# A change to a kernel

A Trainium2 kernel in raw Bass. Each change is traced through the code before it is run; then its result is given, and at the end why.

## The inputs

From the reference program:

~~~python
D_MODEL = 1024
BATCH = 1
SEQ = 1024
DEPTH = 1
N_MEM = 256
MLSTM_HEADS = 4
MLSTM_HEAD_DIM = D_MODEL // 8
SB_HEADS = 4
SB_HEAD_DIM = D_MODEL // 16
MEM_HEADS = 4
MEM_HEAD_DIM = D_MODEL // 16
D_MLSTM = MLSTM_HEADS * MLSTM_HEAD_DIM
D_SB = SB_HEADS * SB_HEAD_DIM
D_MEMX = MEM_HEADS * MEM_HEAD_DIM
D_MIX = D_MLSTM + D_SB + D_MEMX
CONV_WIDTH = 4
CHUNK = 128
Q_BLOCK = 128
EPS = 1e-6
SPLIT_SIZES = (D_MLSTM,) * 5 + (MLSTM_HEADS, MLSTM_HEADS) + (D_SB,) * 4 + (D_MEMX,) * 2
D_IN = sum(SPLIT_SIZES)
kernel_name = "hybrid_mlstm_stickbreak_memxattn_layer"
_drawn_inputs = setup_inputs
def setup_inputs(seed: int = 0) -> dict:
    key = jax.random.key(seed)
    ks = jax.random.split(key, 16)
    f32 = jnp.float32
    nrm = lambda k, s: jax.random.normal(k, s, f32)
    return {
        "x": nrm(ks[0], (BATCH, SEQ, D_MODEL)),
        "mem": nrm(ks[1], (BATCH, N_MEM, D_MODEL)),
        "g_pre": 1.0 + 0.05 * nrm(ks[2], (D_MODEL,)),
        "w_in": nrm(ks[3], (D_MODEL, D_IN)) * D_MODEL ** -0.5,
        "conv_w": nrm(ks[4], (CONV_WIDTH, 2 * D_MLSTM)) * CONV_WIDTH ** -0.5,
        "conv_b": 0.01 * nrm(ks[5], (2 * D_MLSTM,)),
        "i_bias": 0.1 * nrm(ks[6], (MLSTM_HEADS,)),
        "f_bias": jnp.linspace(3.0, 6.0, MLSTM_HEADS, dtype=f32) + 0.1 * nrm(ks[7], (MLSTM_HEADS,)),
        "g_mlstm_head": 1.0 + 0.05 * nrm(ks[8], (D_MLSTM,)),
        "g_sb_head": 1.0 + 0.05 * nrm(ks[9], (D_SB,)),
        "g_mem_head": 1.0 + 0.05 * nrm(ks[10], (D_MEMX,)),
        "g_mem": 1.0 + 0.05 * nrm(ks[11], (D_MODEL,)),
        "w_mem_kv": nrm(ks[12], (D_MODEL, 2 * D_MEMX)) * D_MODEL ** -0.5,
        "w_out": nrm(ks[13], (D_MIX, D_MODEL)) * D_MIX ** -0.5,
        "g_post": 1.0 + 0.05 * nrm(ks[14], (D_MODEL,)),
    }
def setup_inputs(seed=0):
    import zlib
    import numpy as np
    out = dict(_drawn_inputs(seed))
    spreads = {}
    factors = {'conv_b': 21.575,
     'i_bias': 200.0,
     'g_mlstm_head': 15.199,
     'g_sb_head': 4.649,
     'g_mem_head': 4.639,
     'g_mem': 3.259}
    for name, (base, spread) in spreads.items():
        noise = np.random.default_rng([zlib.crc32(name.encode()), seed]).standard_normal(out[name].shape)
        drawn = base * np.exp(spread * noise) if base else spread * noise
        out[name] = __import__('jax').numpy.asarray(drawn.astype(out[name].dtype))
    for name, factor in factors.items():
        out[name] = (out[name] * factor).astype(out[name].dtype)
    return out
~~~

## The kernel

This version passes the check below. Parts that the changes do not touch are left out, as marked.

~~~python
from contextlib import ExitStack
import concourse.bass as bass
from concourse import mybir
ALU = mybir.AluOpType
ACT = mybir.ActivationFunctionType
AX_X = mybir.AxisListType.X
F32 = mybir.dt.float32
F32R = mybir.dt.float32r
BF16 = mybir.dt.bfloat16
P = 128
S = 1024
D = 1024
KT = D // P
NT = S // P
HALF = 512
NM = 256
H = 4
DH = 128
DA = 64
# ... lines 20 to 25 left out
PT_CW, PT_CB, PT_GPRE, PT_GMEM, PT_GM, PT_GS, PT_GC, N_PT = 0, 32, 40, 48, 56, 60, 62, 64
T_KS, T_VS, T_ZS, T_SB, T_CONV, T_VM, T_OUT, T_END = 4, 8, 10, 12, 24, 32, 36, 44
G_KS, G_VS, G_ZS, G_SB, G_CONV, G_VM, G_END = 4, 12, 20, 24, 48, 64, 80
CR = 4
PARTS = 4
ROUNDS = NT // 2
def after(reg, k):
    return reg + (k + 1 + CR)
# ... lines 34 to 51 left out
def hybrid_layer(nc, x, mem, g_pre, w_in, conv_w, conv_b, i_bias, f_bias, g_mlstm_head, g_sb_head,
# ... lines 53 to 60 left out
    with ExitStack() as ctx:
        def sem(name):
            return ctx.enter_context(nc.semaphore(name))
# ... lines 64 to 70 left out
        def place(reg, name, shape, dt=F32):
            n = size[dt]
            for d in shape[1:]:
                n *= d
            t = nc.alloc_sbuf_tensor_at(name, shape, dt, offset=reg["at"])
            reg["at"] += -(-n // 64) * 64
            assert reg["at"] <= reg["end"], name
            return t
# ... lines 79 to 88 left out
        r_c = {"at": at["next"], "end": nc.sbuf_top}
# ... lines 90 to 92 left out
        yg = place(r_yg, "yg", [P, KT, S])
        xr = place(again(r_yg, b_yg), "xr", [P, NT, D])
        qkm = place(r_qk, "qkm", [P, KT, S])
        q = again(r_qk, b_qk)
        mt_hi = place(q, "mt_hi", [P, KT, NM], F32R)
        mt_lo = place(q, "mt_lo", [P, KT, NM], F32R)
        q = again(r_qk, b_qk)
# ... lines 100 to 105 stand in the diff
        gpost = place(q, "gpost", [P, D])
        sq_out = place(q, "sq_out", [P, D])
# ... lines 108 to 110 left out
        mraw = place(q, "mraw", [P, 2, D])
        q = again(r_vm, b_vm)
        row_a = place(q, "row_a", [H, NT, P])
        row_m = place(q, "row_m", [H, NT, P])
        row_b = place(q, "row_b", [H, NT, P])
        row_d = place(q, "row_d", [H, NT, P])
# ... lines 117 to 120 left out
        cb = place(q, "cb", [P, 2, S + 3])
        sg = place(q, "sg", [P, 2, S])
        wraw = place(r_w, "wraw", [P, KT, 264])
        whi = place(r_w, "whi", [P, KT, 264], F32R)
        wlo = place(r_w, "wlo", [P, KT, 264], F32R)
# ... lines 126 to 131 left out
        ts = place(q, "ts", [P, 2, HALF])
# ... lines 133 to 136 left out
        pct = place(q, "pct", [P, 2 * HALF])
        sqc = place(q, "sqc", [P, 2 * H, DA])
        hnc = place(q, "hnc", [P, 2 * H, DA])
        qcz = place(q, "qcz", [P, H, P])
# ... lines 141 to 153 stand in the diff
        cst = place(q, "cst", [P, H, VW])
        hnm = place(q, "hnm", [P, 2, H, P])
        ident = place(r_c, "ident", [P, P])
        identb = place(r_c, "identb", [P, P], BF16)
# ... lines 158 to 160 left out
        pt = place(r_c, "pt", [P, N_PT])
        ifb = place(r_c, "ifb", [H, 2])
        gt = place(r_c, "gt", [P, NT, 2 * H])
        ks = place(r_c, "ks", [P, 2 * H])
        ones = place(r_c, "ones", [P, 1, 1])
        own = place(r_c, "own", [P, 2])
        epsc = place(r_c, "epsc", [P, 1])
# ... lines 168 to 170 left out
        bl_ = place(r_c, "bl", [H, NT])
# ... lines 172 to 174 left out
        cols = place(r_c, "cols", [P, 3, NT * H])
# ... lines 176 to 178 left out
        r8 = place(r_c, "r8", [P, 2 * H])
# ... lines 180 to 183 left out
        den = place(r_c, "den", [P, H])
        r4 = place(r_c, "r4", [P, H])
        ss4 = place(r_c, "ss4", [P, H])
        u4 = place(r_c, "u4", [P, H])
# ... lines 188 to 199 stand in the diff
        w_hi, w_lo = sem("w_hi"), sem("w_lo")
        gw_hi, gw_lo = sem("gw_hi"), sem("gw_lo")
# ... lines 202 to 208 left out
        pj_free = [sem("pj_free0"), sem("pj_free1")]
# ... lines 210 to 212 left out
        ct_done, ct_free = sem("ct_done"), sem("ct_free")
        s_rows = sem("s_rows")
        s_dec = sem("s_dec")
        zs_sig, zs_gate = sem("zs_sig"), sem("zs_gate")
# ... lines 217 to 220 left out
        gs_ready, ts_free = sem("gs_ready"), sem("ts_free")
        cv_first, cv_sum, cv_sig, cv_out = sem("cv_first"), sem("cv_sum"), sem("cv_sig"), sem("cv_out")
# ... lines 223 to 225 left out
        yt_done, y_done = sem("yt_done"), sem("y_done")
# ... lines 227 to 229 left out
        d_ready, st_done, kt_done = sem("d_ready"), sem("st_done"), sem("kt_done")
        sd_ready, kw_ready, n_done, kv_done = sem("sd_ready"), sem("kw_ready"), sem("n_done"), sem("kv_done")
# ... lines 232 to 242 stand in the diff
            "pe": (z_ready, t_ready, av_done, sc_done, pt2_done, oc_done, yt_done, st_done, kt_done, n_done,
                   kv_done, ym_done, yo_done),
            "act": (sg_ready, kp_ready, gs_ready, p_ready, pa_ev, sqc_ready, rsc_ready, d_ready, kw_ready, ns_ready,
                    sqm_ready, rsm_ready, y_hi, rso_ready, cv_first, cv_sig),
# ... lines 247 to 250 left out
        def start(eng, name):
            for s_ in starts_at_cr[name]:
                eng.sem_inc(s_, CR)
        class Chain:
# ... lines 255 to 260 left out
            def loop(self, it, per, first=0):
                self.n -= first * per
                self.it, self.per, self.base = it, per, self.n
            def end(self, end):
                assert self.n - self.base == self.per
                self.n, self.it = self.base + self.per * end, None
        block = ctx.enter_context(nc.Block())
        @block.sync
        def _(sp):
# ... lines 270 to 272 left out
            x3 = x[0].rearrange("(t p) d -> p t d", p=P)
            def raw(n, slot, src):
# ... lines 275 to 281 stand in the diff
                if n != CW * KT:
                    src = src.rearrange("(c p) -> c p", p=P)
                sp.dma_start(prow[row:row + n, :], src).then_inc(s_par, 16)
                row += n
            for i, src in enumerate((i_bias, f_bias)):
                sp.dma_start(ifb[:, i:i + 1], src.rearrange("(h o) -> h o", o=1)).then_inc(s_par, 16)
            for n in range(2):
                sp.dma_start(wraw[:, :, P * n:P * n + P], w_mem3[:, :, P * n:P * n + P]).then_inc(s_raw[n], 16)
            for i in range(4):
                sp.dma_start(xr[:, 2 * i:2 * i + 2, :], x3[:, 2 * i:2 * i + 2, :]).then_inc(s_x[i], 16)
            sp.dma_start(wraw[:, :, 256:264], w_in3[:, :, C_IF:C_IF + 8]).then_inc(s_gw, 16)
# ... lines 293 to 328 left out
            for a in range(2):
                raw(T_OUT + NT - 2 + a, a, w_out3[:, :, D - 256 + P * a:D - 256 + P * a + P])
            sp.wait_ge(st_done, after(0, NT - 1))
            sp.wait_ge(k_staged, after(0, NT - 1))
            sp.wait_ge(q_scaled, after(0, NT - 1))
# ... lines 334 to 348 stand in the diff
            chain = Chain(pool, self_pool)
            pool.memset(identb[:, :], 0.0)
# ... lines 351 to 368 left out
            def low(n, slot, dst=None, col=None):
                pool.wait_ge(w_hi, n + 1)
                raw = wraw[:, :, P * slot:P * slot + P]
                if dst is None:
                    hi, lo = whi[:, :, P * slot:P * slot + P], wlo[:, :, P * slot:P * slot + P]
# ... lines 374 to 385 stand in the diff
                pool.wait_ge(pj_free[half], G_VS // 2)
            with pool.Fori(0, 2) as hp:
                for what, j, part in order:
                    if what == "scores" and j % 2 == 0:
                        i = j // 2
                        pool.wait_ge(z_ready, after(hp * 16, 2 * i - 3))
                        pool.tensor_tensor(qz[:, i % 2, :, :],
                                           qk_s[:, bass.ds(hp * S + i * P, P)].unsqueeze(1).broadcast_to([P, 2, P]),
                                           own[:, :].unsqueeze(2).broadcast_to([P, 2, P]), ALU.mult).then_inc(q_staged, 1)
                    if what == "proj" and j % 2 == 1 and part == PARTS - 1:
                        low(T_SB + hp * 6 + j // 2, (j // 2) % 2)
            with pool.Fori(0, 4) as it:
                for a in range(2):
                    low(T_CONV + it * 2 + a, a)
# ... lines 400 to 408 stand in the diff
                    c = pool.tensor_tensor(qcz[:, 2 * m:2 * m + 2, :],
                                           q_c[:, m, P * b:P * b + P].unsqueeze(1).broadcast_to([P, 2, P]),
# ... lines 411 to 421 stand in the diff
                pool.wait_ge(kt_done, after(c0, a - 2))
                pool.tensor_tensor(kst[:, b, :, :], qkm[:, H:2 * H, tok],
                                   ones[:, :, :].broadcast_to([P, H, P]), ALU.mult).then_inc(k_staged, 1)
                pool.wait_ge(s_nm[b], c0 * 8 + 16 * (a // 2 + 1))
                pool.tensor_tensor(dm[:, b, :, :], dm[:, b, :, :],
                                   maskd[:, :].unsqueeze(1).broadcast_to([P, H, P]), ALU.add).then_inc(nm_masked, 1)
                pool.wait_ge(s_iw[b], c0 * 8 + 16 * (a // 2 + 1))
                pool.wait_ge(n_done, after(c0, a - 2))
                pool.tensor_tensor(qs2[:, b, :, :], qkm[:, 0:H, tok], iwb[:, b, :, :], ALU.mult).then_inc(q_scaled, 1)
# ... lines 431 to 434 left out
            with pool.Fori(0, ROUNDS - 1) as it:
                for a in range(2):
                    stage(it * 2, a + 2)
# ... lines 438 to 448 stand in the diff
            WEIGHTS_STAY = [(0, i, k) for k in range(KT) for i in range(2)] + [(1, 0, k) for k in range(KT)]
            WEIGHTS_MOVE = [(i, 0, k) for k in range(KT) for i in range(2)] + [(0, 1, k) for k in range(KT)]
            def product(dst, stat, move, passes, lo, first=0, end=3 * KT, before=None):
                for n in range(first, end):
                    i, j, k = passes[n]
                    if n == LOW and lo is not None:
                        pe.wait_ge(w_lo, lo)
# ... lines 456 to 461 left out
            def feature_group(slot, half, lo, part=None, b=None, before=None):
                size = 3 * KT // PARTS
                first, end = (0, 3 * KT) if part is None else (size * part, size * (part + 1))
# ... lines 465 to 582 left out
            def v_group(n):
                if n % NT == 0:
                    pe.wait_ge(w_hi, T_VM + 2 * (n // NT) + 2)
                pe.wait_ge(pj_free[n % 2], G_VM // 2 + n // 2)
                token_group(n % NT, n % 2, 256, T_VM + 2 * (n // NT) + 2).then_inc(pj_done, 1)
            def turn_out(b):
                pe.wait_ge(hn_ready, after(0, b))
                pe.wait_ge(y_done, after(0, b - 1))
                for m in range(4):
                    last = pe.transpose(bank(7, P, P * m), hnc[:, 2 * m:2 * m + 2, :].rearrange("p a b -> p (a b)"),
                                        ident[:, :])
                last.then_inc(yt_done, 1)
# ... lines 595 to 599 left out
                                     start=True, stop=True)
                last.then_inc(sc_done, 1)
# ... lines 602 to 609 stand in the diff
                for m in range(2 * H):
                    last = pe.transpose(bank(4 + m // 4, P, P * (m % 4)), pc[:, m // 2, P * (m % 2):P * (m % 2) + P],
                                        ident[:, :])
# ... lines 613 to 619 stand in the diff
                for h in range(H):
# ... lines 621 to 624 left out
            for half in range(2):
                pe.wait_ge(pj_free[half], G_END // 2)
# ... lines 627 to 678 left out
            def output(reg, a, half):
                y = (y_first[0][:, :, :], y_first[1][:, :, :]) if a == 0 else (whi[:, :, P:2 * P], wlo[:, :, P:2 * P])
                return product(bank(2 * a + half), lambda i, k: y[i][:, k, :],
                               lambda j, k: htp[j][:, k, HALF * half:HALF * half + HALF], WEIGHTS_MOVE,
                               T_OUT + 4 * half + 4 if isinstance(reg, int) and reg == 0 else None)
            pe.wait_ge(y_lo, after(0, 0))
            pe.wait_ge(w_hi, T_OUT + 4)
            output(0, 0, 0)
            m_turn(NT - 2, 1)
            pe.wait_ge(w_hi, T_END)
            output(0, 0, 1).then_inc(yo_done, 1)
            pe.wait_ge(y_lo, after(0, 1))
            pe.wait_ge(ygm_done, after(0, NT - 1))
            output(0, 1, 0)
            output(0, 1, 1).then_inc(yo_done, 1)
            with pe.Fori(1, ROUNDS) as it:
# ... lines 695 to 701 stand in the diff
            start(act, "act")
            chain = Chain(act, self_act)
            def func(dst, src, f, **kw):
                return act.activation(dst, src, f, **kw)
            act.preload_act_table_set("natural_log_exp_and_others")
            act.wait_ge(c_ready, 1)
            def high(n, slot, half_n, freed, col=None):
                act.wait_ge(s_raw[slot], half_n * 16 + 16)
# ... lines 710 to 722 stand in the diff
            act.wait_ge(pt_done, 1)
            func(pt[:, :], bank(7, N_PT), ACT.Copy).then_inc(pt_ready, 1)
            def split_high(n, dst, width, g):
                act.wait_ge(tr_done, n + 1)
                func(dst, bank(2 + n % 6, width), ACT.Copy, scale=g).then_inc(hi_done, 1)
            act.wait_ge(pt_ready, 1)
            for k in range(KT):
                split_high(k, mt_hi[:, k, :], NM, pt[:, PT_GMEM + k:PT_GMEM + k + 1])
# ... lines 731 to 751 stand in the diff
                     ).then_inc(pj_free[b], 1)
            sb_copy(G_KS, 0, 0, 0)
            x_high(1)
# ... lines 755 to 766 stand in the diff
            flat = lambda r: r[:, :, :].rearrange("h c t -> h (c t)")
            func(flat(row_a), ps[0:H, 2 * HALF:4 * HALF], ACT.Identity, bias=ifb[:, 0:1]).then_inc(row_act, 1)
            func(flat(row_m), ps[0:H, 4 * HALF:6 * HALF], ACT.Identity, bias=ifb[:, 1:2]).then_inc(row_act, 1)
            act.wait_ge(row_dve, 1)
            func(flat(row_b), flat(row_b), ACT.Exp, scale=-1.0).then_inc(row_act, 1)
# ... lines 772 to 794 stand in the diff
                          allow_slow_non_contiguous=True).then_inc(s_dec, 16)
            with act.Fori(0, 2) as hp:
                for what, j, part in order:
                    if what == "scores":
# ... lines 799 to 805 left out
                        func(keep[:, hh, 0:n], z, ACT.Sigmoid, scale=-(DA ** -0.5)).then_inc(kp_ready, 1)
                        func(beta[:, hh, 0:n], z, ACT.Sigmoid, scale=DA ** -0.5).then_inc(sg_ready, 1)
                    if what == "proj" and part == PARTS - 1:
                        tile, half = j // 2, j % 2
                        act.wait_ge(pj_done, hp * 12 + (G_SB + j + 1))
                        tok = slice(HALF * half, HALF * half + HALF)
                        ygf = yg[:, :, :].rearrange("p m t -> p (m t)")
                        if tile < 2:
                            func(ygf[:, bass.ds(hp * (2 * S) + (tile * S + half * HALF), HALF)], bank(half), ACT.Sigmoid
                                 ).then_inc(pj_free[half], 1)
                        elif tile < 4:
                            act.wait_ge(ts_free, after(hp * 4, j - 4 - 2))
                            func(ts[:, half, :], bank(half), ACT.Sigmoid).then_inc(gs_ready, 1)
                        elif tile == 4:
                            func(ygf[:, bass.ds(hp * S + (6 * S + half * HALF), HALF)], bank(half), ACT.Sigmoid
# ... lines 821 to 826 stand in the diff
                    m = it * 2 + a
                    for half in range(2):
                        act.wait_ge(pj_done, it * 4 + (G_CONV + 2 * a + half + 1))
# ... lines 830 to 841 stand in the diff
                    func(sg[:, a, :], qk, ACT.Sigmoid).then_inc(cv_sig, 1)
            act.preload_act_table_set("natural_log_exp_and_others")
            def probabilities(b):
                act.wait_ge(mx_ready, after(0, b))
                act.wait_ge(pt2_done, after(0, b - 1))
                for h in range(H):
                    c = func(pc[:, h, :], bank(2 + h // 2, NM, NM * (h % 2)), ACT.Exp, bias=nmx[:, h:h + 1],
                             scale=DA ** -0.5, accum_out=sums[:, h:h + 1])
                c.then_inc(p_ready, 1)
            def v_copy(n):
                u, tt = n // NT, n % NT
                act.wait_ge(pj_done, G_VM + n + 1)
                func(vm4[:, tt, 2 * u:2 * u + 2, 0:DH],
                     bank(n % 2, 2 * DH).rearrange("p (a e) -> p a e", a=2), ACT.Copy).then_inc(pj_free[n % 2], 1)
            probabilities(0)
            act.wait_ge(cv_out, after(0, 7))
            for b in range(NT):
# ... lines 859 to 861 left out
                func(pct[:, HALF:2 * HALF], bank(5), ACT.Copy).then_inc(pa_ev, 1)
# ... lines 863 to 872 left out
                func(sqc[:, H:2 * H, :].rearrange("p h e -> p (h e)"), bank(6, H * DA), ACT.Square
                     ).then_inc(sqc_ready, 1)
# ... lines 875 to 881 stand in the diff
                for h in range(H):
                    c = func(dm[:, b, h, :], dm[:, b, h, :], ACT.Exp, bias=col(c0, 0, a, h))
# ... lines 884 to 930 left out
            def out_rms(it, a):
                act.wait_ge(yo_done, after(it * 2, a))
                chain(func(sq_out[:, :], ps[:, 2 * a * HALF:(2 * a + 2) * HALF], ACT.Square, accum_out=sso[:, a:a + 1]))
                chain(func(sso[:, a:a + 1], sso[:, a:a + 1], ACT.Ln, bias=epsc[:, :], scale=1.0 / D))
                act.wait_ge(on_ready, after(it * 2, a - 2))
                func(rso[:, a:a + 1], sso[:, a:a + 1], ACT.Exp, scale=-0.5).then_inc(rso_ready, 1)
            y_high(0, 1)
            act.wait_ge(s_gp, 16)
            with act.Fori(0, ROUNDS - 1) as it:
                chain.loop(it, 4)
                for a in range(2):
# ... lines 942 to 949 stand in the diff
            chain = Chain(dve, self_dve)
            def scale(i, src, t, at0):
                dve.wait_ge(rs_ready, i + 1)
                for k in range(2):
                    dve.tensor_scalar(src[:, t + k, :], src[:, t + k, :], rsx[:, at0 + k:at0 + k + 1], None,
                                      ALU.mult).then_inc(xn_ready, 1)
# ... lines 956 to 974 left out
            for n in range(2):
                dve.wait_ge(pj_done, n + 1)
                dve.tensor_copy(k_c[:, n, :], bank(n, NM)).then_inc(pj_free[n], 1)
            x_low(0)
            scale(3, xr, 4, 4)
            for n in range(2):
                dve.wait_ge(pj_done, n + 3)
# ... lines 982 to 987 stand in the diff
                dve.tensor_copy(v_s[:, tt, :], bank(tt % 2, 256)).then_inc(pj_free[tt % 2], 1)
            def raw_gate(n):
                a, half = n // 2, n % 2
                dve.wait_ge(pj_done, G_ZS + n + 1)
                dve.tensor_copy(yg[:, 4 + a, HALF * half:HALF * half + HALF], bank(half)).then_inc(pj_free[half], 1)
            raw_gate(0)
            step = Chain(dve, row_dve)
            flat = lambda r: r[:, :, :].rearrange("h c t -> h (c t)")
            dve.wait_ge(row_act, 2)
            step(dve.scalar_tensor_tensor(out=flat(row_b), in0=flat(row_m), scalar=-1.0, in1=flat(row_m),
# ... lines 998 to 1003 stand in the diff
                                          op0=ALU.min, op1=ALU.subtract))
# ... lines 1005 to 1014 stand in the diff
            step(dve.tensor_tensor(row_d[:, :, :], row_a[:, :, :], ml[:, :].unsqueeze(2).broadcast_to([H, NT, P]),
                                   ALU.subtract))
            step(dve.scalar_tensor_tensor(out=flat(row_b), in0=flat(row_b), scalar=-1.0, in1=flat(row_m),
                                          op0=ALU.mult, op1=ALU.subtract))
            step(dve.tensor_tensor(row_iw[:, :, :], mp[:, :].unsqueeze(2).broadcast_to([H, NT, P]), row_m[:, :, :],
# ... lines 1020 to 1031 stand in the diff
                def shares(j):
                    hh, n = j % 2, P * (j // 2 + 1)
# ... lines 1034 to 1060 left out
                for what, j, part in order:
# ... lines 1062 to 1073 left out
                    if what == "values" and (i < 4 or part == 1):
# ... lines 1075 to 1078 left out
                        dve.tensor_copy(os_[:, :, :, :].rearrange("p i h e -> p (i h e)")[
                            :, bass.ds(hp * (2 * DA) + (i * H * DA + hh * DA), DA)], bank(7, DA)).then_inc(o_ev, 1)
                    if what == "proj" and part == PARTS - 1:
                        if late is not None:
                            gates(late)
                        late = j
# ... lines 1085 to 1122 stand in the diff
                dve.wait_ge(oc_done, after(0, b - 1))
# ... lines 1124 to 1129 stand in the diff
                dve.tensor_tensor(u8[:, :], ss8[:, :], r8[:, :], ALU.mult).then_inc(ssc_ready, 1)
                dve.wait_ge(rsc_ready, after(0, b))
                chain(dve.tensor_tensor(cf8[:, :], l8[:, :], r8[:, :], ALU.mult))
                dve.wait_ge(yt_done, after(0, b - 1))
                dve.tensor_tensor(hnc[:, 0:H, :], os_[:, :, :, :].rearrange("p i h e -> p (i h) e")[
# ... lines 1135 to 1141 stand in the diff
            dve.wait_ge(s_dec, 16)
            def decayed_scores(c0, a):
# ... lines 1144 to 1147 left out
                dve.tensor_tensor(sd[:, b, :, :], bank(0).rearrange("p (h t) -> p h t", h=H), dm[:, b, :, :],
                                  ALU.mult).then_inc(sd_ready, 1)
# ... lines 1150 to 1174 left out
            def gated(c0, a):
# ... lines 1176 to 1178 left out
                dve.tensor_tensor(y, y, bank(2 + b).rearrange("p (h t) -> p h t", h=H), ALU.mult).then_inc(ygm_done, 1)
            def chunk_round(c0, first=False, final=False):
                for a in range(2):
# ... lines 1182 to 1185 left out
                    mean_squares(c0, a)
                    if not (first and a == 0):
# ... lines 1188 to 1193 stand in the diff
                chunk_round(it * 2)
            chain.end(ROUNDS - 1)
# ... lines 1196 to 1203 left out
            def out_norm(it, a):
                dve.wait_ge(rso_ready, after(it * 2, a))
                dve.wait_ge(s_out[a], it * 16 + 16)
                dve.scalar_tensor_tensor(out=ot[:, a, :], in0=ps[:, 2 * a * HALF:(2 * a + 2) * HALF],
                                         scalar=rso[:, a:a + 1], in1=gpost[:, :], op0=ALU.mult, op1=ALU.mult
                                         ).then_inc(on_ready, 1)
            y_low(0, 1)
            dve.wait_ge(s_gp, 16)
            with dve.Fori(0, ROUNDS - 1) as it:
# ... lines 1213 to 1220 stand in the diff
    import numpy as _np
    import concourse.bacc as _bacc
# ... lines 1223 to 1235 left out
~~~

## The check

Each version is built for the chip and then run in the instruction-level simulator with its race detector on. The run must end, and the outputs must be finite and agree with the reference within bounds. A version can fail by a data race, a semaphore race, a deadlock, NaN or inf, wrong values, a read of memory that it has not written, or a refusal by the build. The simulator fills memory that was never written with NaN and refuses most reads of bytes that still belong to an earlier tile.

## Change 1, to the kernel above

~~~diff
--- before.py
+++ after.py
@@ -100,6 +100,7 @@
         qk_s = place(q, "qk_s", [P, 4 * S])
         v_s = place(q, "v_s", [P, NT, H * DA])
         row_iw = place(q, "row_iw", [H, NT, P])
+        row_e = place(q, "row_e", [H, NT, P])
         q = again(r_qk, b_qk)
         xt = place(q, "xt", [P, 2, D])
         ot = place(q, "ot", [P, 2, D])
@@ -141,13 +142,13 @@
         q = again(r_wk, b_wk)
         dm = place(q, "dm", [P, 2, H, P])
         iwb = place(q, "iwb", [P, 2, H, P])
-        sd = place(q, "sd", [P, 2, H, P])
         sqm = place(q, "sqm", [P, H, P])
         q = again(r_os, b_os)
         y_first = [place(q, name, [P, KT, P], F32R) for name in ("y_first_hi", "y_first_lo")]
         q = again(r_qc, b_qc)
         kst = place(q, "kst", [P, 2, H, P])
         qs2 = place(q, "qs2", [P, 2, H, P])
+        sd = place(q, "sd", [P, 2, H, P])
         q = {"at": b_w + KT * 264 * 4, "end": r_w["end"]}
         kw = place(q, "kw", [P, 2, H, P])
         ns = place(q, "ns", [P, 2, H, VW])
@@ -188,12 +189,13 @@
         l4 = place(r_c, "l4", [P, H])
         cf4 = place(r_c, "cf4", [P, H])
         sso = place(r_c, "sso", [P, 2])
+        sso_half = place(r_c, "sso_half", [P, 1])
         rso = place(r_c, "rso", [P, 2])
         ps = ctx.enter_context(nc.psum_tensor("ps", [P, 8 * HALF], F32))
         def bank(b, n=HALF, off=0, parts=P):
             return ps[0:parts, b * HALF + off:b * HALF + off + n]
         s_par = sem("s_par")
-        s_mem = sem("s_mem")
+        s_mem = [sem("s_mem0"), sem("s_mem1")]
         s_x = [sem(f"s_x{i}") for i in range(4)]
         s_raw = [sem("s_raw0"), sem("s_raw1")]
         s_gw = sem("s_gw")
@@ -232,11 +234,13 @@
         c_upd, ns_ready, sqm_ready, ssm_ready = sem("c_upd"), sem("ns_ready"), sem("sqm_ready"), sem("ssm_ready")
         rsm_ready, hnm_ready, ym_done, ygm_done = sem("rsm_ready"), sem("hnm_ready"), sem("ym_done"), sem("ygm_done")
         y_hi, y_lo, yo_done = sem("y_hi"), sem("y_lo"), sem("yo_done")
+        yo_half, ot_last = sem("yo_half"), sem("ot_last")
         s_xt = [sem("s_xt0"), sem("s_xt1")]
         s_gp = sem("s_gp")
         rso_ready, on_ready, ot_ready = sem("rso_ready"), sem("on_ready"), sem("ot_ready")
         s_out = [sem("s_out0"), sem("s_out1")]
         self_act, self_dve, self_pool = sem("self_act"), sem("self_dve"), sem("self_pool")
+        dve_low = sem("dve_low")
         vm_ones = sem("vm_ones")
         cb_zero, cst_zero, waited = sem("cb_zero"), sem("cst_zero"), sem("waited")
         starts_at_cr = {
@@ -275,7 +279,8 @@
                 sp.wait_ge(w_hi, n - 1)
                 sp.wait_ge(w_lo, n - 1)
                 sp.dma_start(wraw[:, :, P * slot:P * slot + P], src).then_inc(s_raw[slot], 16)
-            sp.dma_start(mraw[:, :, :], mem[0].rearrange("(t p) d -> p t d", p=P)).then_inc(s_mem, 16)
+            for t in range(2):
+                sp.dma_start(mraw[:, t, :], mem[0][P * t:P * t + P, :]).then_inc(s_mem[t], 16)
             row = 0
             for src, n in ((conv_w.rearrange("j (c p) -> (j c) p", p=P), CW * KT), (conv_b, KT), (g_pre, KT),
                            (g_mem, KT), (g_mlstm_head, 4), (g_sb_head, 2), (g_mem_head, 2)):
@@ -334,15 +339,26 @@
             for a in range(2):
                 sp.sem_inc(s_out[a], 16)
             sp.dma_start(gpost[:, :], bass.AP(g_post.tensor, 0, [[0, P], [1, D]])).then_inc(s_gp, 16)
-            with sp.Fori(0, ROUNDS) as it:
-                for a in range(2):
-                    sp.wait_ge(ot_ready, after(it * 2, a - 2))
-                    sp.dma_start(xt[:, a, :], x[0][bass.ds(it * 256 + a * P, P), :]).then_inc(s_xt[a], 16)
-                for a in range(2):
-                    sp.wait_ge(ot_ready, after(it * 2, a))
-                    sp.dma_start(out[0][bass.ds(it * 256 + a * P, P), :], ot[:, a, :]).then_inc(s_out[a], 16)
+            def residual_in(it, a):
+                sp.wait_ge(ot_ready, after(it * 2, a - 2))
+                sp.dma_start(xt[:, a, :], x[0][bass.ds(it * 256 + a * P, P), :]).then_inc(s_xt[a], 16)
+            def result_out(it, a):
+                sp.wait_ge(ot_ready, after(it * 2, a))
+                sp.dma_start(out[0][bass.ds(it * 256 + a * P, P), :], ot[:, a, :]).then_inc(s_out[a], 16)
+            with sp.Fori(0, ROUNDS - 1) as it:
+                for a in range(2):
+                    residual_in(it, a)
+                for a in range(2):
+                    result_out(it, a)
             for a in range(2):
-                sp.wait_ge(s_out[a], 16 * (ROUNDS + 1))
+                residual_in(ROUNDS - 1, a)
+            result_out(ROUNDS - 1, 0)
+            for half, added, count in ((1, ot_ready, after(0, NT - 1)), (0, ot_last, 1)):
+                sp.wait_ge(added, count)
+                cols_ = slice(HALF * half, HALF * half + HALF)
+                sp.dma_start(out[0][S - P:S, cols_], ot[:, 1, cols_]).then_inc(s_out[1], 16)
+            for a in range(2):
+                sp.wait_ge(s_out[a], 16 * (ROUNDS + 1 + a))
         @block.gpsimd
         def _(pool):
             start(pool, "pool")
@@ -374,12 +390,17 @@
                 else:
                     hi, lo = ht_hi[:, :, col], ht_lo[:, :, col]
                 pool.tensor_tensor(lo, raw, hi.bitcast(F32), ALU.subtract).then_inc(w_lo, 1)
+            def low_by_dve(count):
+                pool.wait_ge(dve_low, count)
+                pool.sem_inc(w_lo, 1)
             for n in range(T_VS):
                 low(n, n % 2)
             pool.wait_ge(gw_hi, 1)
             pool.tensor_tensor(wlo[:, :, 256:264], wraw[:, :, 256:264], whi[:, :, 256:264].bitcast(F32),
                                ALU.subtract).then_inc(gw_lo, 1)
-            for n in range(T_VS, T_SB):
+            low(T_VS, 0)
+            low_by_dve(1)
+            for n in range(T_ZS, T_SB):
                 low(n, n % 2)
             pool.wait_ge(lo_done, 24)
             for half in range(2):
@@ -400,9 +421,7 @@
             pool.wait_ge(pj_free[0], G_CONV // 2)
             pool.wait_ge(pj_free[1], G_CONV // 2)
             pool.wait_ge(av_done, after(0, 2 * NSEG - 1))
-            chain(pool.memset(r8[:, :], 1.0))
-            for a in range(2):
-                low(T_VM + a, a)
+            pool.memset(r8[:, :], 1.0)
             for b in range(NT):
                 pool.wait_ge(sc_done, after(0, b - 1))
                 for m in range(2):
@@ -411,11 +430,13 @@
                                            own[:, :].unsqueeze(2).broadcast_to([P, 2, P]), ALU.mult)
                 c.then_inc(qc_staged, 1)
                 if b == 0:
+                    for a in range(2):
+                        low(T_VM + a, a)
                     pool.wait_ge(cv_out, after(0, 7))
                     pool.memset(vm4[:, :, :, DH:VW], 1.0).then_inc(vm_ones, 1)
                 if b == NT // 2:
-                    for a in range(2):
-                        low(T_VM + 2 + a, a)
+                    low(T_VM + 2, 0)
+                    low_by_dve(2)
             def stage(c0, a):
                 b = a % 2
                 tok = bass.ds(c0 * P + a * P, P)
@@ -438,11 +459,15 @@
                     low_out(it * 2, a)
             low_out(NT - 2, 0)
             low_out(NT - 2, 1)
-            with pool.Fori(0, ROUNDS) as it:
-                for a in range(2):
-                    pool.wait_ge(on_ready, after(it * 2, a))
-                    pool.wait_ge(s_xt[a], it * 16 + 16)
-                    pool.tensor_tensor(ot[:, a, :], ot[:, a, :], xt[:, a, :], ALU.add).then_inc(ot_ready, 1)
+            def residual(it, a, first=0):
+                pool.wait_ge(on_ready, after(it * 2, a))
+                pool.wait_ge(s_xt[a], it * 16 + 16)
+                pool.tensor_tensor(ot[:, a, first:D], ot[:, a, first:D], xt[:, a, first:D], ALU.add).then_inc(ot_ready, 1)
+            with pool.Fori(0, ROUNDS - 1) as it:
+                for a in range(2):
+                    residual(it, a)
+            residual(ROUNDS - 1, 0)
+            residual(ROUNDS - 1, 1, HALF)
         @block.tensor
         def _(pe):
             LOW = 2 * KT
@@ -602,8 +627,8 @@
             scores(0)
             for b in range(NT):
                 v_group(2 * b)
-                if b:
-                    turn_out(b - 1)
+                if b == 0:
+                    v_group(1)
                 pe.wait_ge(p_ready, after(0, b))
                 pe.wait_ge(pa_ev, after(0, b - 1))
                 pe.wait_ge(pd_ev, after(0, b - 1))
@@ -613,7 +638,9 @@
                 last.then_inc(pt2_done, 1)
                 if b < NT - 1:
                     scores(b + 1)
-                v_group(2 * b + 1)
+                if b:
+                    v_group(2 * b + 1)
+                    turn_out(b - 1)
                 pe.wait_ge(pa_ev, after(0, b))
                 pe.wait_ge(pd_ev, after(0, b))
                 pe.wait_ge(hn_ready, after(0, b - 1))
@@ -695,7 +722,7 @@
                 for a in range(2):
                     pe.wait_ge(y_lo, after(it * 2, a))
                     pe.wait_ge(on_ready, after(it * 2, a - 2))
-                    output(it, a, 0)
+                    output(it, a, 0).then_inc(yo_half, 1)
                     output(it, a, 1).then_inc(yo_done, 1)
         @block.scalar
         def _(act):
@@ -710,13 +737,14 @@
                 act.wait_ge(pj_done, freed)
                 dst = whi[:, :, P * slot:P * slot + P] if col is None else ht_hi[:, :, col]
                 func(dst, wraw[:, :, P * slot:P * slot + P], ACT.Copy).then_inc(w_hi, 1)
-            def rms(tiles, src, at0):
+            def rms(tiles, src, at0, landed=None):
                 for i, t in enumerate(tiles):
+                    if landed is not None:
+                        act.wait_ge(landed[i], 16)
                     chain(func(sq_in[:, :], src[:, t, :], ACT.Square, accum_out=ssx[:, at0 + i:at0 + i + 1]))
                 chain(func(ssx[:, at0:at0 + 2], ssx[:, at0:at0 + 2], ACT.Ln, bias=epsc[:, :], scale=1.0 / D))
                 func(rsx[:, at0:at0 + 2], ssx[:, at0:at0 + 2], ACT.Exp, scale=-0.5).then_inc(rs_ready, 1)
-            act.wait_ge(s_mem, 16)
-            rms((0, 1), mraw, 8)
+            rms((0, 1), mraw, 8, s_mem)
             for n in range(2):
                 act.wait_ge(s_raw[n], 16)
                 func(whi[:, :, P * n:P * n + P], wraw[:, :, P * n:P * n + P], ACT.Copy).then_inc(w_hi, 1)
@@ -731,21 +759,22 @@
             def x_rms(i):
                 act.wait_ge(s_x[i], 16)
                 rms((2 * i, 2 * i + 1), xr, 2 * i)
-            def x_high(h2):
-                for k in range(KT):
+            def x_high(h2, ks_=range(KT)):
+                for k in ks_:
                     split_high(8 + 8 * h2 + k, ht_hi[:, k, HALF * h2:HALF * h2 + HALF], HALF,
                                pt[:, PT_GPRE + k:PT_GPRE + k + 1])
             x_rms(0)
             x_rms(1)
             high(2, 0, 1, 1)
+            x_high(0, range(0, 4))
             high(3, 1, 1, 2)
-            x_high(0)
+            x_high(0, range(4, KT))
             x_rms(2)
+            high(4, 0, 2, 4)
+            high(5, 1, 2, 4)
             x_rms(3)
             act.wait_ge(s_gw, 16)
             func(whi[:, :, 256:264], wraw[:, :, 256:264], ACT.Copy).then_inc(gw_hi, 1)
-            high(4, 0, 2, 4)
-            high(5, 1, 2, 4)
             def sb_copy(g, tile, half, b):
                 act.wait_ge(pj_done, g + 1)
                 func(qk_s[:, tile * S + half * HALF:tile * S + half * HALF + HALF], bank(b), ACT.Copy
@@ -755,12 +784,12 @@
             sb_copy(G_KS + 1, 1, 0, 1)
             sb_copy(G_KS + 2, 0, 1, 0)
             high(T_KS + 2, 0, T_KS // 2 + 1, G_KS + 3)
+            high(T_KS + 3, 1, T_KS // 2 + 1, G_KS + 4)
             sb_copy(G_KS + 3, 1, 1, 1)
-            high(T_KS + 3, 1, T_KS // 2 + 1, G_KS + 4)
             for a in range(2):
-                for half in range(2):
-                    sb_copy(G_KS + 4 + 2 * a + half, 2 + a, half, half)
+                sb_copy(G_KS + 4 + 2 * a, 2 + a, 0, 0)
                 high(T_VS + a, a, T_VS // 2, G_KS + 4 + 2 * a + 2)
+                sb_copy(G_KS + 5 + 2 * a, 2 + a, 1, 1)
             for a in range(2):
                 high(T_ZS + a, a, T_ZS // 2, G_ZS)
             act.wait_ge(rt_done, 1)
@@ -772,23 +801,17 @@
             act.wait_ge(row_act, 3)
             func(flat(row_b), flat(row_b), ACT.Ln, bias=onec[0:H, :]).then_inc(row_act, 1)
             high(T_SB, 0, T_SB // 2, G_ZS + 2)
+            high(T_SB + 1, 1, T_SB // 2, G_SB)
             act.wait_ge(row_dve, 16)
             func(flat(row_iw), flat(row_iw), ACT.Exp).then_inc(row_act, 1)
+            act.wait_ge(ct_done, 1)
+            func(cols[:, 0, :], bank(6, NT * H), ACT.Copy)
+            func(cols[:, 1:3, :].rearrange("p r n -> p (r n)"), bank(6, 2 * NT * H, NT * H), ACT.Exp).then_inc(ct_free, 1)
+            act.preload_act_table_set("sigmoid_and_others")
             act.wait_ge(row_dve, 17)
             act.dma_start(rows_dram[0].rearrange("h (c t) -> h c t", c=NT), row_m[:, :, :]).then_inc(s_rows, 16)
             act.wait_ge(row_act, 5)
             act.dma_start(rows_dram[1].rearrange("h (c t) -> h c t", c=NT), row_iw[:, :, :]).then_inc(s_rows, 16)
-            high(T_SB + 1, 1, T_SB // 2, G_SB)
-            act.wait_ge(ct_done, 1)
-            func(cols[:, 0, :], bank(6, NT * H), ACT.Copy)
-            func(cols[:, 1:3, :].rearrange("p r n -> p (r n)"), bank(6, 2 * NT * H, NT * H), ACT.Exp).then_inc(ct_free, 1)
-            for n in range(4):
-                a, half = n // 2, n % 2
-                act.wait_ge(pj_free[half], G_ZS // 2 + a + 1)
-                if n >= 2:
-                    act.wait_ge(zs_gate, n - 1)
-                func(ts[:, n % 2, :], yg[:, 4 + a, HALF * half:HALF * half + HALF], ACT.Sigmoid).then_inc(zs_sig, 1)
-            act.wait_ge(zs_gate, 4)
             act.wait_ge(s_rows, 32)
             act.dma_start(dec[:, :, :].rearrange("p h (c o) -> p (h c) o", o=1),
                           bass.AP(rows_dram.tensor, H * S + P - 1, [[0, P], [P, H * NT], [1, 1]]),
@@ -821,6 +844,14 @@
                                  ).then_inc(gs_ready, 1)
                         if half == 1:
                             high(None, tile % 2, hp * 3 + (T_SB + tile + 2) // 2, hp * 12 + (G_SB + j + 1))
+            for n in range(4):
+                a, half = n // 2, n % 2
+                act.wait_ge(pj_free[half], G_ZS // 2 + a + 1)
+                if n < 2:
+                    act.wait_ge(ts_free, after(0, 2 * 4 - 1))
+                else:
+                    act.wait_ge(zs_gate, n - 1)
+                func(ts[:, n % 2, :], yg[:, 4 + a, HALF * half:HALF * half + HALF], ACT.Sigmoid).then_inc(zs_sig, 1)
             act.wait_ge(cb_zero, 1)
             with act.Fori(0, 4) as it:
                 for a in range(2):
@@ -830,12 +861,12 @@
                         act.wait_ge(cv_sum, after(it * 2, a - 2))
                         func(cb[:, a, 3 + HALF * half:3 + HALF * half + HALF], bank(half), ACT.Copy
                              ).then_inc(pj_free[half], 1)
+                    high(None, a, it + (T_CONV // 2 + 1), it * 4 + (G_CONV + 2 * a + 2))
                     for half in range(2):
                         act.wait_ge(pj_free[half], it * 2 + (G_CONV // 2 + a + 1))
                     qk = qkm[:, :, :].rearrange("p m t -> p (m t)")[:, bass.ds(m * S, S)]
                     func(qk, cb[:, a, 3:3 + S], ACT.Identity, bias=pt[:, bass.ds(m + PT_CB, 1)],
                          scale=pt[:, bass.ds(m + (PT_CW + 3 * KT), 1)]).then_inc(cv_first, 1)
-                    high(None, a, it + (T_CONV // 2 + 1), it * 4 + (G_CONV + 2 * a + 2))
                     act.wait_ge(cv_sum, after(it * 2, a))
                     act.wait_ge(cv_out, after(it * 2, a - 2))
                     act.sem_inc(waited, 1)
@@ -875,7 +906,6 @@
                 act.wait_ge(ssc_ready, after(0, b))
                 chain(func(l8[:, :], u8[:, :], ACT.Ln, bias=epsc[:, :], scale=1.0 / DA))
                 func(l8[:, :], l8[:, :], ACT.Exp, scale=-0.5).then_inc(rsc_ready, 1)
-            act.wait_ge(y_done, after(0, NT - 1))
             def decays(c0, a):
                 b = a % 2
                 act.wait_ge(nm_masked, after(c0, a))
@@ -942,8 +972,15 @@
                     out_rms(it, a)
                     y_high(it + 1, a)
             chain.end(ROUNDS - 1)
-            for a in range(2):
-                out_rms(ROUNDS - 1, a)
+            out_rms(ROUNDS - 1, 0)
+            act.wait_ge(yo_half, 2 * (ROUNDS - 1))
+            chain(func(sq_out[:, 0:HALF], bank(2), ACT.Square, accum_out=sso[:, 1:2]))
+            act.wait_ge(yo_done, after(0, NT - 1))
+            chain(func(sq_out[:, HALF:D], bank(3), ACT.Square, accum_out=sso_half[:, :]))
+            chain(func(sso[:, 1:2], sso_half[:, :], ACT.Identity, bias=sso[:, 1:2]))
+            chain(func(sso[:, 1:2], sso[:, 1:2], ACT.Ln, bias=epsc[:, :], scale=1.0 / D))
+            act.wait_ge(on_ready, after(0, NT - 3))
+            func(rso[:, 1:2], sso[:, 1:2], ACT.Exp, scale=-0.5).then_inc(rso_ready, 1)
         @block.vector
         def _(dve):
             start(dve, "dve")
@@ -982,6 +1019,11 @@
                 dve.tensor_copy(v_c[:, n, :], bank(n, NM)).then_inc(pj_free[n], 1)
             scale(4, xr, 6, 6)
             x_low(1)
+            def low(n):
+                dve.wait_ge(w_hi, n + 1)
+                dve.tensor_tensor(wlo[:, :, P:2 * P], wraw[:, :, P:2 * P], whi[:, :, P:2 * P].bitcast(F32),
+                                  ALU.subtract).then_inc(dve_low, 1)
+            low(T_VS + 1)
             for tt in range(NT):
                 dve.wait_ge(pj_done, G_VS + tt + 1)
                 dve.tensor_copy(gt[:, tt, :], bank(tt % 2, 8, 256)).then_inc(gt_ready, 1)
@@ -998,6 +1040,7 @@
                                           op0=ALU.mult, op1=ALU.max))
             step(dve.memset(flat(row_d), 1.0))
             step(dve.memset(row_d[:, :, 0:1], 0.0))
+            step(dve.memset(flat(row_e), 0.0))
             raw_gate(1)
             dve.wait_ge(row_act, 4)
             step(dve.scalar_tensor_tensor(out=flat(row_m), in0=flat(row_m), scalar=0.0, in1=flat(row_b),
@@ -1005,10 +1048,9 @@
             step(dve.tensor_tensor_scan(flat(row_b), flat(row_d), flat(row_m), 0.0, ALU.mult, ALU.add))
             step(dve.tensor_tensor(flat(row_a), flat(row_a), flat(row_b), ALU.subtract))
             step(dve.tensor_copy(bl_[:, :], row_b[:, :, P - 1]))
-            step(dve.memset(flat(row_d), 0.0))
-            step(dve.tensor_copy(row_d[:, 1:NT, 0], bl_[:, 0:NT - 1]))
+            step(dve.tensor_copy(row_e[:, 1:NT, 0], bl_[:, 0:NT - 1]))
             raw_gate(2)
-            step(dve.tensor_tensor_scan(flat(row_m), flat(row_d), flat(row_a), 0.0, ALU.add, ALU.max))
+            step(dve.tensor_tensor_scan(flat(row_m), flat(row_e), flat(row_a), 0.0, ALU.add, ALU.max))
             step(dve.tensor_copy(ml[:, :], row_m[:, :, P - 1]))
             step(dve.memset(mp[:, 0:1], 0.0))
             step(dve.tensor_tensor(mp[:, 1:NT], bl_[:, 0:NT - 1], ml[:, 0:NT - 1], ALU.add))
@@ -1020,12 +1062,6 @@
                                    ALU.subtract))
             step(dve.tensor_scalar(flat(row_m), flat(row_m), -1.0, None, ALU.mult))
             raw_gate(3)
-            for n in range(4):
-                a, half = n // 2, n % 2
-                y = yg[:, 4 + a, HALF * half:HALF * half + HALF]
-                dve.wait_ge(zs_sig, n + 1)
-                dve.scalar_tensor_tensor(out=y, in0=y, scalar=pt[:, PT_GS + a:PT_GS + a + 1], in1=ts[:, n % 2, :],
-                                         op0=ALU.mult, op1=ALU.mult).then_inc(zs_gate, 1)
             with dve.Fori(0, 2) as hp:
                 chain.loop(hp, 16 + 4)
                 ygf = yg[:, :, :].rearrange("p m t -> p (m t)")
@@ -1085,38 +1121,47 @@
                 if late is not None:
                     gates(late)
             chain.end(2)
+            for n in range(4):
+                a, half = n // 2, n % 2
+                y = yg[:, 4 + a, HALF * half:HALF * half + HALF]
+                dve.wait_ge(zs_sig, n + 1)
+                dve.scalar_tensor_tensor(out=y, in0=y, scalar=pt[:, PT_GS + a:PT_GS + a + 1], in1=ts[:, n % 2, :],
+                                         op0=ALU.mult, op1=ALU.mult).then_inc(zs_gate, 1)
             dve.wait_ge(av_done, after(0, 2 * NSEG - 1))
             dve.memset(cb[:, :, 0:3], 0.0).then_inc(cb_zero, 1)
-            with dve.Fori(0, 4) as it:
-                chain.loop(it, 4)
-                for a in range(2):
-                    m = it * 2 + a
-                    qk = qkm[:, :, :].rearrange("p m t -> p (m t)")[:, bass.ds(m * S, S)]
-                    dve.wait_ge(cv_first, after(it * 2, a))
-                    for j in (2, 1, 0):
-                        c = dve.scalar_tensor_tensor(out=qk, in0=cb[:, a, j:j + S],
-                                                     scalar=pt[:, bass.ds(m + (PT_CW + j * KT), 1)], in1=qk,
-                                                     op0=ALU.mult, op1=ALU.add)
-                        if j:
-                            chain(c)
-                    c.then_inc(cv_sum, 1)
-                    dve.wait_ge(cv_sig, after(it * 2, a))
-                    dve.scalar_tensor_tensor(out=qk, in0=qk, scalar=ks[:, bass.ds(m, 1)], in1=sg[:, a, :],
-                                             op0=ALU.mult, op1=ALU.mult).then_inc(cv_out, 1)
-            chain.end(4)
-            def gate(b):
-                dve.wait_ge(yt_done, after(0, b))
-                y = yg[:, 4:8, P * b:P * b + P]
-                dve.tensor_tensor(y, y, bank(7).rearrange("p (m t) -> p m t", m=4), ALU.mult).then_inc(y_done, 1)
             def maximum(b):
                 dve.wait_ge(sc_done, after(0, b))
                 chain(dve.tensor_reduce(mx[:, :], ps[:, 2 * HALF:4 * HALF].rearrange("p (h m) -> p h m", h=H),
                                         AX_X, ALU.max))
                 dve.tensor_scalar(nmx[:, :], mx[:, :], -(DA ** -0.5), None, ALU.mult).then_inc(mx_ready, 1)
-            maximum(0)
+            def conv_tile(it, a):
+                m = it * 2 + a
+                qk = qkm[:, :, :].rearrange("p m t -> p (m t)")[:, bass.ds(m * S, S)]
+                dve.wait_ge(cv_first, after(it * 2, a))
+                for j in (2, 1, 0):
+                    c = dve.scalar_tensor_tensor(out=qk, in0=cb[:, a, j:j + S],
+                                                 scalar=pt[:, bass.ds(m + (PT_CW + j * KT), 1)], in1=qk,
+                                                 op0=ALU.mult, op1=ALU.add)
+                    if j:
+                        chain(c)
+                c.then_inc(cv_sum, 1)
+                if isinstance(m, int) and m == 7:
+                    maximum(0)
+                dve.wait_ge(cv_sig, after(it * 2, a))
+                dve.scalar_tensor_tensor(out=qk, in0=qk, scalar=ks[:, bass.ds(m, 1)], in1=sg[:, a, :],
+                                         op0=ALU.mult, op1=ALU.mult).then_inc(cv_out, 1)
+            with dve.Fori(0, 3) as it:
+                chain.loop(it, 4)
+                for a in range(2):
+                    conv_tile(it, a)
+            chain.end(3)
+            for a in range(2):
+                conv_tile(3, a)
+            def gate(b):
+                dve.wait_ge(yt_done, after(0, b))
+                y = yg[:, 4:8, P * b:P * b + P]
+                dve.tensor_tensor(y, y, bank(7).rearrange("p (m t) -> p m t", m=4), ALU.mult).then_inc(y_done, 1)
             for b in range(NT):
-                if b:
-                    gate(b - 1)
                 dve.wait_ge(p_ready, after(0, b))
                 chain(dve.reciprocal(r8[:, H:2 * H], sums[:, :]))
                 dve.wait_ge(pt2_done, after(0, b))
@@ -1124,6 +1169,10 @@
                 dve.tensor_copy(pct[:, 0:HALF], bank(4)).then_inc(pd_ev, 1)
                 if b < NT - 1:
                     maximum(b + 1)
+                if b == NT // 2 - 1:
+                    low(T_VM + 3)
+                if b:
+                    gate(b - 1)
                 dve.wait_ge(sqc_ready, after(0, b))
                 chain(dve.tensor_reduce(ss8[:, :], sqc[:, :, :], AX_X, ALU.add))
                 chain(dve.tensor_tensor(ss8[:, :], ss8[:, :], r8[:, :], ALU.mult))
@@ -1135,7 +1184,6 @@
                     :, H * b:H * b + H, :], cf8[:, 0:H].unsqueeze(2).broadcast_to([P, H, DA]), ALU.mult)
                 dve.tensor_tensor(hnc[:, H:2 * H, :], bank(6, H * DA).rearrange("p (h e) -> p h e", h=H),
                                   cf8[:, H:2 * H].unsqueeze(2).broadcast_to([P, H, DA]), ALU.mult).then_inc(hn_ready, 1)
-            gate(NT - 1)
             dve.wait_ge(pj_done, G_END)
             chain(dve.memset(cst[:, :, :], 0.0))
             dve.sem_inc(cst_zero, 1)
@@ -1188,6 +1236,7 @@
                         gated(c0, a - 1)
                     normed(c0, a)
             decayed_scores(0, 0)
+            gate(NT - 1)
             chunk_round(0, first=True)
             with dve.Fori(1, ROUNDS - 1) as it:
                 chain.loop(it, 2 * 6, 1)
@@ -1213,8 +1262,19 @@
                 for a in range(2):
                     out_norm(it, a)
                     y_low(it + 1, a)
-            for a in range(2):
-                out_norm(ROUNDS - 1, a)
+            out_norm(ROUNDS - 1, 0)
+            dve.wait_ge(rso_ready, after(0, NT - 1))
+            dve.wait_ge(s_out[1], 16 * ROUNDS)
+            for half in (1, 0):
+                cols_ = slice(HALF * half, HALF * half + HALF)
+                c = dve.scalar_tensor_tensor(out=ot[:, 1, cols_], in0=bank(2 + half), scalar=rso[:, 1:2],
+                                             in1=gpost[:, cols_], op0=ALU.mult, op1=ALU.mult)
+                if half:
+                    c.then_inc(on_ready, 1)
+                else:
+                    chain(c)
+            dve.wait_ge(s_xt[1], 16 * ROUNDS)
+            dve.tensor_tensor(ot[:, 1, 0:HALF], ot[:, 1, 0:HALF], xt[:, 1, 0:HALF], ALU.add).then_inc(ot_last, 1)
 _INS = ["x", "mem", "g_pre", "w_in", "conv_w", "conv_b", "i_bias", "f_bias", "g_mlstm_head", "g_sb_head",
         "g_mem_head", "g_mem", "w_mem_kv", "w_out", "g_post"]
 def kernel(**inputs):
~~~

### Trace

1. The diff, in order.
   - `row_e` added in the qk overlay; `sd` moves from `b_wk` to `b_qc`; `sso_half` added; `s_mem` becomes two semaphores; `yo_half`, `ot_last`, `dve_low` added.
   - SP: `mem` arrives in two DMAs; the output loop runs ROUNDS-1 times, with a tail that stores the last tile in halves.
   - Pool: `low_by_dve` stands in for two `low` calls; the `r8` memset loses its chain; the T_VM lows move; the residual tail is halved.
   - PE: `turn_out` and `v_group` are reordered; `yo_half` is incremented.
   - ACT: several `high` calls move; the zs sigmoids follow the hp loop; the `y_done` wait goes; the last RMS is split.
   - DVE: `low` added; `row_e` replaces the second use of `row_d`; the zs gates move; `conv_tile` is peeled; `gate` moves; the last norm is halved.

2. Does `row_e` fit? `qk_s` takes 16384 bytes, `v_s` 8192, `row_iw` 4096 and `row_e` 4096, together 32768. `qkm` in the same region is 8*1024*4 = 32768. It fits exactly. `step(dve.memset(flat(row_e), 0.0))` writes it before the copy and the scan. One step is added and one removed, so ACT's waits on 16 and 17 keep their meaning, and its wait on 1 precedes both.

3. `s_mem[0]` and `s_mem[1]` each receive 16, and `rms` waits for 16 on each before its Square. This closes.

4. Early highs. `high(4)` and `high(5)` wait for `pj_done` 4. DVE frees the first two banks, and its `scale(3)` needs `rs_ready` 4, which `x_rms(2)` supplies before them. `high(3)` now follows four `x_high` steps. Whether PE transposes 8..11 before group 2 is in left-out lines.

5. `high(T_KS+3)` waits for `pj_done` 8, so group 7 on bank 1. That bank's earlier group 5 was evacuated by `sb_copy(G_KS + 1, ...)`. `high(T_VS+a)` waits for 10 and 12, groups 9 and 11 on bank 1, whose predecessors 7 and 9 are copied earlier. No cycle.

6. The zs sigmoids reuse `ts`. `after(0, 7)` is 12, which is CR 4 plus eight frees over the two hp trips. Trips n=2 and 3 wait for `zs_gate` 1 and 2. The hp loop writes yg blocks 0..3 and 6..7, never 4 or 5. DVE issues `cb_zero` after the gates. Closed.

7. `conv_tile`: each of three trips makes four chain calls, as `chain.loop(it, 4)` says. The peeled tile 7 calls `maximum(0)` after `cv_sum`. It needs `sc_done`, which depends on the conv projections, and these need only `cv_sum` up to tile 5. No wait on tile 7's `cv_out` stands in the printed part of that path.

8. `r8` memset without chain: the later qcz operation carries `qc_staged`. `reciprocal` on DVE reaches it through scores, `mx_ready` and `p_ready`. The two qcz operations with one increment already lean on the same completion order of one Pool queue, and memset shares no bytes with its neighbours on Pool. Closed for semaphores.

9. The b loop. At b=3 DVE runs `maximum(4)`, then `low(T_VM + 3)`, before `sqc_ready`. PE issues `scores(4)`, `v_group(7)` and `turn_out(2)`, whose needs come from trip 2. `gate(2)` follows. The `high` that feeds the low is in unprinted ACT lines. Nothing printed makes a cycle.

10. Tail. `yo_half` gets 2*3 = 6, matching `2 * (ROUNDS - 1)`, and the last increment follows bank 2 of tile 7. `yo_done` waits for 12. `s_out[1]` is 64 before the final tile: 16 + 3*16. Two half stores add 32, giving 96 = 16*(4+1+1). Half 1 is written by DVE, added by Pool, and stored after `ot_ready` 12; half 0 goes through `chain` and `ot_last`. The column ranges are disjoint.

11. `low_by_dve`: can `w_lo` rise before the preceding Pool subtraction ends? The lines are `low(T_VM + 2, 0)`, then `pool.wait_ge(dve_low, count)` and `pool.sem_inc(w_lo, 1)`. The subtraction increments `w_lo` by `then_inc` on its completion. `sem_inc` is attached to no engine instruction. The Trainium skill, in "PSUM — Partial Sum Buffer", states that the sequencer waits only for dispatch of earlier engine instructions, so a separate increment with no wait on them or drain before it is no completion signal.

12. Does `dve_low` order the two? DVE's subtraction needs `w_hi` T_VM+4 = 36 and works on slot 1. Nothing in it waits for Pool's slot 0 subtraction. With both issued, `w_lo` at 34 may receive Pool's completion or the loose `sem_inc` first.

13. Is there a waiter on the intermediate value? SP's `raw(n, ...)` has `sp.wait_ge(w_lo, n - 1)`. For T_OUT = 36 the value is 35. Whether SP already knows both increments by then is in left-out lines. If it does not and the loose one meets the wait, the DMA can overwrite `wraw` slot 0 while Pool still reads it. Slot 0's high ends one operation before slot 1's, while Pool has the slower two-input rate, so the finishes are close.

14. The first use has the same form: `low(T_VS, 0)`, then `low_by_dve(1)`. `raw(T_ZS=10)` waits for `w_lo` 9, and it is 8 before both increments. The route to `dve_low` 1 goes through `w_hi` 10 and `raw(9)`, which waits only for `w_lo` 8. Pool's subtraction of tile 8 is again not on that path. By contrast, the `cst` memset is chained before `dve.sem_inc(cst_zero, 1)`; no such wait stands here.

15. `sd` and `gate(NT - 1)`: `sd` is written after PE's score product. Bank 7's next PE writer and the ordering of the `b_qc` tenants are left out, so nothing is proved there.

16. The strongest finding is the wait on `w_lo` 9, which two unordered increments can meet. The data race on `wraw` is its consequence and is only possible, not certain. The forecast is a semaphore race, with real room for a pass.

Verdict before the run: it fails with a semaphore race (chance of passing: 45 in 100).

### Result

The version failed with a semaphore race.

~~~text
SemaphoreRace: Pool (I-513) increments semaphore 111:w_lo from 9 to 10 and is not ordered after SP (I-186)'s wait for it >= 9, which can be met by Pool (I-511) (incremented it to 9) and also by this update: on hardware the wait may pass after either.
~~~

## Trying a fix

Steps 11 to 14 already found this fault. Pool's I-511 is the subtraction of `low(T_VS, 0)`, taking `w_lo` to 9; I-513 is the bare `sem_inc` in `low_by_dve(1)`. SP's I-186 is the wait in `raw(10, ...)`. The other `low_by_dve` call has the same form at 35.

~~~diff
--- before.py
+++ after.py
@@ -391,5 +391,6 @@
                     hi, lo = ht_hi[:, :, col], ht_lo[:, :, col]
                 pool.tensor_tensor(lo, raw, hi.bitcast(F32), ALU.subtract).then_inc(w_lo, 1)
-            def low_by_dve(count):
+            def low_by_dve(count, n):
+                pool.wait_ge(w_lo, n)
                 pool.wait_ge(dve_low, count)
                 pool.sem_inc(w_lo, 1)
@@ -400,5 +401,5 @@
                                ALU.subtract).then_inc(gw_lo, 1)
             low(T_VS, 0)
-            low_by_dve(1)
+            low_by_dve(1, T_VS + 1)
             for n in range(T_ZS, T_SB):
                 low(n, n % 2)
@@ -437,5 +438,5 @@
                 if b == NT // 2:
                     low(T_VM + 2, 0)
-                    low_by_dve(2)
+                    low_by_dve(2, T_VM + 3)
             def stage(c0, a):
                 b = a % 2
~~~

Pool now waits for `w_lo` 9 and 35, the counts its own preceding subtractions complete, before each bare increment. Each bare increment is then ordered after the subtraction's. The subtractions need nothing that the new waits hold back, so no cycle arises. The counts follow one increment per tile. The main risk is a second fault hidden so far, above all in the moved `sd` and `gate(NT - 1)`, whose neighbours are left out. Chance of passing: 77 in 100.

The patched version passed the check.

The patched version passed, so with these waits neither site trips the detector; it was not run on a chip. The patch cures the fault. It gives up Pool's freedom to send its bare increment before its own subtraction has ended; DVE's share of the work stays. The two sites were changed together, and no run tested the one at 35 alone.

## Why change 1 failed

A wait for at least a count races with an increment it did not count when that increment can meet it too and is ordered neither after the wait nor after the increments it counted. The message reports that Pool's I-513 is not ordered after SP's wait and can meet it too. Nothing orders I-513 after the completion of I-511, the increment that the wait counts, either. The Trainium skill's PSUM page gives the reason: the sequencer waits for dispatch, not completion, of earlier engine instructions.

By that page a chip can be harmed: the DMA may overwrite `wraw` while Pool still reads it (not run). The earlier kernel used `low` for both tiles, so each increment was attached to a subtraction on Pool.

The trace in hindsight. The forecast was right. Steps 11 and 14 decided it, and both hold.

Step 13's second site, `w_lo` 35, was not reported by this run; the patched version guards it with `T_VM + 3`. Its `raw` call and the `high` calls behind "Slot 0's high ends one operation before slot 1's" are left out, so the closeness of the finishes is a guess. Steps 4, 9 and 15 also stopped at left-out lines. The patched version leaves the code of steps 2 to 10 and 15 unchanged, so the simulator check raised none of those doubts.

To carry over. When work counted on one semaphore is split between two engines and one share is passed on by a bare `sem_inc`, look for a waiter on the value between the two increments. If there is one, check that the bare increment is ordered after the increments that the wait counts, or after the wait itself.
